# A change to a kernel

A Trainium2 kernel in Tile. Each change is traced through the code before it is run; then its result is given, and at the end why.

## The inputs

From the reference program:

~~~python
D_MODEL = 1024
BATCH = 1
SEQ = 512
DEPTH = 1
HEAD_DIM = 64
BLK = 128
RMS_EPS = 1e-6
NSA_HEADS = 8
NSA_KV_GROUPS = 2
NSA_CMP_LEN = 32
NSA_CMP_STRIDE = 16
NSA_CMP_HIDDEN = 256
NSA_SLC_LEN = 64
NSA_N_SEL = 16
NSA_WINDOW = 512
DIL_CONFIGS = ((128, 1), (512, 4), (2048, 16))
DIL_HEADS_PER_GROUP = 4
DIL_HEADS = DIL_HEADS_PER_GROUP * len(DIL_CONFIGS)
D_FF = ((8 * D_MODEL // 3 + 127) // 128) * 128
Q_NSA = NSA_HEADS * HEAD_DIM
KV_NSA = NSA_KV_GROUPS * HEAD_DIM
GATE_NSA = NSA_HEADS * 3
QKV_DIL = DIL_HEADS * HEAD_DIM
IN_DIM = Q_NSA + 6 * KV_NSA + GATE_NSA + 3 * QKV_DIL + 2 * D_MODEL
DIL_OUT = DIL_HEADS_PER_GROUP * HEAD_DIM
kernel_name = "hybrid_nsa_dilated_macaron_block"
_drawn_inputs = setup_inputs
def setup_inputs(seed: int = 0) -> dict:
    key = jax.random.key(seed)
    ks = iter(jax.random.split(key, 32))
    def w(shape, fan_in):
        return jax.random.normal(next(ks), (DEPTH,) + shape, jnp.float32) * fan_in ** -0.5
    def gain():
        return 1.0 + 0.01 * jax.random.normal(next(ks), (DEPTH, D_MODEL), jnp.float32)
    inp = {}
    inp["x"] = jax.random.normal(next(ks), (BATCH, SEQ, D_MODEL), jnp.float32)
    inp["ffn1_pre"] = gain()
    inp["ffn1_post"] = gain()
    inp["ffn1_w_gate"] = w((D_MODEL, D_FF), D_MODEL)
    inp["ffn1_w_up"] = w((D_MODEL, D_FF), D_MODEL)
    inp["ffn1_w_down"] = w((D_FF, D_MODEL), D_FF)
    inp["mix_pre"] = gain()
    inp["mix_post"] = gain()
    inp["w_in"] = w((D_MODEL, IN_DIM), D_MODEL)
    inp["nsa_pe_k"] = 0.1 * jax.random.normal(next(ks), (DEPTH, NSA_CMP_LEN, HEAD_DIM), jnp.float32)
    inp["nsa_w_ck1"] = w((NSA_CMP_LEN * HEAD_DIM, NSA_CMP_HIDDEN), NSA_CMP_LEN * HEAD_DIM)
    inp["nsa_w_ck2"] = w((NSA_CMP_HIDDEN, HEAD_DIM), NSA_CMP_HIDDEN)
    inp["nsa_pe_v"] = 0.1 * jax.random.normal(next(ks), (DEPTH, NSA_CMP_LEN, HEAD_DIM), jnp.float32)
    inp["nsa_w_cv1"] = w((NSA_CMP_LEN * HEAD_DIM, NSA_CMP_HIDDEN), NSA_CMP_LEN * HEAD_DIM)
    inp["nsa_w_cv2"] = w((NSA_CMP_HIDDEN, HEAD_DIM), NSA_CMP_HIDDEN)
    inp["w_nsa_o"] = w((Q_NSA, D_MODEL), Q_NSA)
    inp["w_dil_o"] = w((DIL_OUT, D_MODEL), DIL_OUT)
    inp["w_mix_out"] = w((D_MODEL, D_MODEL), D_MODEL)
    inp["ffn2_pre"] = gain()
    inp["ffn2_post"] = gain()
    inp["ffn2_w_gate"] = w((D_MODEL, D_FF), D_MODEL)
    inp["ffn2_w_up"] = w((D_MODEL, D_FF), D_MODEL)
    inp["ffn2_w_down"] = w((D_FF, D_MODEL), D_FF)
    return inp
def setup_inputs(seed=0):
    import zlib
    import numpy as np
    out = dict(_drawn_inputs(seed))
    spreads = {}
    factors = {'ffn1_pre': 6.258,
     'ffn1_post': 8.0,
     'mix_pre': 5.249,
     'mix_post': 47.695,
     'nsa_pe_k': 8.0,
     'ffn2_pre': 64.0,
     'ffn2_post': 64.0,
     'nsa_pe_v': 8.0}
    for name, (base, spread) in spreads.items():
        noise = np.random.default_rng([zlib.crc32(name.encode()), seed]).standard_normal(out[name].shape)
        drawn = base * np.exp(spread * noise) if base else spread * noise
        out[name] = __import__('jax').numpy.asarray(drawn.astype(out[name].dtype))
    for name, factor in factors.items():
        out[name] = (out[name] * factor).astype(out[name].dtype)
    return out
~~~

## The kernel

This version passes the check below. Parts that the changes do not touch are left out, as marked.

~~~python
from contextlib import ExitStack, nullcontext
import concourse.bass as bass
import concourse.tile as tile
from concourse import mybir
from concourse.masks import make_identity
F32 = mybir.dt.float32
F32R = mybir.dt.float32r
BF16 = mybir.dt.bfloat16
I32 = mybir.dt.int32
AF = mybir.ActivationFunctionType
OP = mybir.AluOpType
AX = mybir.AxisListType
PSUM = bass.MemoryType.PSUM
P = 128
D = 1024
S = 512
KT = D // P
NT = S // P
DFF = 2816
NF = DFF // P
MIX_TAIL = 8
POP = 3
BUSY = 4, 2, 5, 2, 4
GATES_AHEAD = 4
LAG = 2
EPS = 1e-6
NCMP = 31
FILL = 1e36
FLOOR = 1e32
C_Q, C_KC, C_VC, C_KS, C_VS, C_KW, C_VW, C_G = 0, 512, 640, 768, 896, 1024, 1152, 1280
C_QD, C_KD, C_VD, C_GA = 1304, 2072, 2840, 3608
SLOTS = dict(x=8, Q=4, KA=4, KB=4, V=4, CP=4, W=2, SP=11, PT=8, of=2, ring=3, CB=1, N=1, NN=3)
ACT_TAGS = dict(E=["Q"] * 4 + ["KA"] * 4 + ["KB"] * 4 + ["x"] * 8 + ["of"] * 2, X=["SP"] * 11,
                O=["PT"] * 8 + ["W"] * 2 + ["CB"], Y=["CP"] * 4 + ["V"] * 2)
SPLIT_TAGS = dict(X=["Q"] * 4 + ["KA"] * 2, O=["V"] * 2 + ["KA"] * 2 + ["KB"] * 4 + ["SP"] * 11 + ["PT"] * 3,
                  Y=["PT"] * 5 + ["W"] * 2 + ["CB"] + ["Q"] * 4)
T_TAGS = ["NN"] * 3 + ["N"] + ["PT"] * 8 + ["CB"]
STRASSEN = range(2, NF // 2), range(1, NF // 2)
AHEAD = {0: 10}
DEFER = 0, 1, 2, 9, 10
HELD = 4, 7, 10
SUM_TAGS = {2: ["KB"] * 4, 3: ["x"] * 4, 4: ["V"] * 4, 5: ["x"] * 4, 6: ["V"] * 4, 7: ["of"] * 2 + ["V"] * 2,
            8: ["of"] * 2 + ["V"] * 2, 9: ["KB"] * 4}
STEPS = (2, 2, 2), (4, 2)
EARLY = 5
HOLD_TAGS = ["W"] * 2 + ["Q"] * 4 + ["KA"] * 2 + ["V"] * 2 + ["CB", "ring"]
PS_BUFS = dict(S=3, T=2, V=1, F=2)
PS_TAGS = [t for t in PS_BUFS for _ in range(PS_BUFS[t])]
WHOLE = "VV", "xx"
OPEN = ("SS", "TT", "SS", "FF")
AFTER_FFN, AFTER_MIX = ("SS", "FF", "SS", "TT"), ("SS", "TT", "FF", "SV")
class Layer:
    def __init__(self, ctx, tc, a):
        self.tc, self.nc, self.a = tc, tc.nc, a
        self.pool = ctx.enter_context(tc.tile_pool(name="sb", bufs=1))
        self.psum = ctx.enter_context(tc.tile_pool(name="ps", bufs=1, space=PSUM))
        self.nps = 0
        self.whole = {}
        self.consts()
    def slot(self, tag, dt=F32, shape=(P, S)):
        return self.pool.tile(list(shape), dt, name=tag + "_s", tag=tag, bufs=SLOTS[tag])
    def sbt(self, tag, shape, dt=F32, bufs=1):
        return self.pool.tile(list(shape), dt, name=tag + "_t", tag=tag, bufs=bufs)
    def bank(self, tag=None):
        if tag is None:
            tag = PS_TAGS[self.nps % 8]
            self.nps += 1
        return self.psum.tile([P, S], F32, name="pb_" + tag, tag="p" + tag, bufs=PS_BUFS[tag])
    def consts(self):
        nc, a = self.nc, self.a
        self.ident = self.sbt("ident", [P, P])
        make_identity(nc, self.ident)
        self.mhalf = self.sbt("mhalf", [P, 1])
        nc.vector.memset(self.mhalf, -0.5)
    def raw(self, src, shape):
        r = self.pool.tile([P] + list(shape), F32, name="raw", tag="raw", bufs=3)
        self.nc.sync.dma_start(r, src)
        return r
    def wpair(self, shape):
        n = 1
        for s in shape:
            n *= s
        out = []
        for tag in ("whi", "wlo"):
            w = self.pool.tile([P, 1024], F32R, name=tag, tag=tag, bufs=3)[:, :n]
            if len(shape) == 2:
                w = w.rearrange("p (a b) -> p a b", b=shape[1])
            out.append(w)
        return out
    def split(self, dsthi, dstlo, src, behind=None):
        if behind is None:
            self.last_cast = self.nc.scalar.copy(dsthi, src).ins
        else:
            with self.tc.issue_after(behind[0]):
                self.last_cast = self.nc.scalar.copy(dsthi, src).ins
            with self.tc.issue_after(behind[1]):
                self.last_rest = self.nc.vector.tensor_sub(dstlo, src, dsthi.bitcast(F32)).ins
            return
        self.last_rest = self.nc.vector.tensor_sub(dstlo, src, dsthi.bitcast(F32)).ins
    def wslots(self, src, tag, behind=None):
        out = [], []
        for h in range(2):
            w = [self.slot(tag, F32R).rearrange("p (k f) -> p k f", k=4) for _ in range(2)]
            self.split(w[0], w[1], src[:, 4 * h:4 * h + 4], behind if h else None)
            for o, v in zip(out, w):
                o.extend(v[:, k] for k in range(4))
        return out
    def ktiles(self, w):
        return [[v[:, k] for k in range(KT)] for v in w]
    def wsplit(self, src, shape, behind=None):
        hi, lo = self.wpair(shape)
        self.split(hi, lo, src, behind)
        return hi, lo
    def mm3(self, out, lhi, llo, rhi, rlo, start, stop, skip=False):
        mm = self.nc.tensor.matmul
        mm(out, lhi, rhi, start=start, stop=False, skip_group_check=skip)
        mm(out, lhi, rlo, start=False, stop=False, skip_group_check=skip)
        mm(out, llo, rhi, start=False, stop=stop, skip_group_check=skip)
    def meansq(self, src, n, f=1.0, junk=None):
        if junk is None:
            junk = self.sbt("junk", [P, S], BF16)
        s = self.sbt("ss", [P, 1], bufs=8)
        self.nc.scalar.activation(junk[:, :n], src, AF.Square, scale=f * D ** -0.5, accum_out=s)
        return s
    def rstd(self, parts, f=1.0):
        nc = self.nc
        eps = f * f * EPS
        v = self.sbt("rs", [P, 1], bufs=4)
        if len(parts) == 2:
            nc.vector.tensor_scalar(v, parts[0], parts[1], eps, op0=OP.add, op1=OP.add)
        else:
            nc.vector.tensor_scalar(v, parts[0], eps, None, op0=OP.add)
        r = self.sbt("rs2", [P, 1], bufs=4)
        nc.gpsimd.tensor_tensor(out=r, in0=v, in1=self.mhalf, op=OP.pow)
        return r
    def gains(self, vecs):
        out = []
        for v in vecs:
            gs = [self.slot("CP") for _ in range(2)] if v is not None else None
            for h in range(2 if gs else 0):
                self.nc.sync.dma_start(gs[h], v[h * S:(h + 1) * S].partition_broadcast(P))
            out.append(gs)
        return out
    def row_spread(self, v, tags):
        nc = self.nc
        ones = self.sbt("ones", [1, P])
        nc.vector.memset(ones, 1.0)
        out = []
        for h in range(2):
            row = self.slot("SP")[0:1]
            nc.scalar.dma_start(row, v[h * S:(h + 1) * S].unsqueeze(0))
            b = self.bank(tags[h])
            nc.tensor.matmul(b, ones, row, start=True, stop=True)
            out.append(b)
        return out
    def new_xT(self):
        self.xht = self.sbt("xh", [P, KT, S], F32R)
        self.xlt = self.sbt("xl", [P, KT, S], F32R)
        self.xh = [self.xht[:, k] for k in range(KT)]
        self.xl = [self.xlt[:, k] for k in range(KT)]
    def squares(self, t):
        return [self.meansq(x, S) for x in self.x[2 * t:2 * t + 2]]
    def new_whole(self, half):
        self.whole[half] = [[self.slot(tag).rearrange("p (k c) -> p k c", k=2) for _ in range(2)] for tag in WHOLE[half]]
    def norm_steps(self, t, pre, tags, whole=False):
        nc = self.nc
        xn = self.sbt("tmp", [P, D], bufs=2)
        c = slice(t * P, (t + 1) * P)
        xh, xl = self.xht, self.xlt
        pt = {}
        def scale(h, r):
            hc = slice(h * S, (h + 1) * S)
            nc.vector.scalar_tensor_tensor(xn[:, hc], self.x[2 * t + h], r, pre[h], op0=OP.mult, op1=OP.mult)
        def transpose(h):
            pt[h] = self.bank(tags[h])
            for j in range(4):
                nc.tensor.transpose(pt[h][:, j * P:(j + 1) * P], xn[:, (4 * h + j) * P:(4 * h + j + 1) * P], self.ident)
        def cast(h):
            self.last_cast = nc.scalar.copy(xh[:, 4 * h:4 * h + 4, c], pt[h].rearrange("p (j c) -> p j c", j=4)).ins
        def rest(h):
            ks = slice(4 * h, 4 * h + 4)
            self.last_rest = nc.vector.tensor_sub(xl[:, ks, c], pt[h].rearrange("p (j c) -> p j c", j=4), xh[:, ks, c].bitcast(F32)).ins
        def full(h):
            if not whole:
                return
            if t % 2 == 0 and h == 0:
                self.new_whole(t // 2)
            for j in range(2):
                o = self.whole[t // 2][h][j][:, :, (t % 2) * P:(t % 2 + 1) * P]
                self.last_cast = nc.scalar.copy(o, pt[h][:, 2 * j * P:2 * (j + 1) * P].rearrange("p (j c) -> p j c", j=2)).ins
        return scale, transpose, cast, rest, full
    def norm_T(self, t, pre, tags, sq=None, r=None, whole=False):
        r = r or self.rstd(sq or self.squares(t))
        scale, transpose, cast, rest, full = self.norm_steps(t, pre, tags, whole)
        for h in range(2):
            scale(h, r)
        def transposes():
            for h in range(2):
                transpose(h)
                cast(h)
                rest(h)
            for h in range(2):
                full(h)
        return transposes
    def down(self, acts, wload, nk, tail, tags, post, finish):
        nc = self.nc
        gain = None
# ... lines 208 to 212 left out
            def mm(t, k, w):
                c = slice(t * P, (t + 1) * P)
                hi, lo = acts[k]
                self.mm3(banks[t], hi[:, c], lo[:, c], w[0], w[1], k == 0, k == nk - 1)
# ... lines 217 to 246 left out
    def ffn(self, n, wg, wu, wd, post, finish, xsrc, tags, nps, aside=None):
        nc = self.nc
        H = S // 2
        raws = {}
        first = {}
        def unit(m, f, slots=False):
            w = {"g": wg, "u": wu}[m]
            if self.pre_split:
                return self.pre_split.pop(0)
            if f % 2 == 0:
                raws[m] = self.raw(w[:, f * P:(f + 2) * P].rearrange("(k p) f -> p k f", p=P), [KT, 2 * P])
            src = raws[m][:, :, (f % 2) * P:(f % 2 + 1) * P]
            if slots:
                return self.wslots(src, "SP", (self.last_cast, self.last_update) if n else None)
            return self.ktiles(self.wsplit(src, [KT, P]))
        def mms(w, b, lo, hi):
            c = slice(lo, hi)
            for k in range(KT):
                self.mm3(b[:, c], w[0][k], w[1][k], self.xh[k][:, c], self.xl[k][:, c], lo + k == 0, k == KT - 1, lo > 0)
        def weight_sums(p):
            if n or p in AHEAD.values():
                return
            if p in SUM_TAGS:
                self.early_sums(p, wd, [self.slot(tag) for tag in SUM_TAGS[p]])
                return
            r = self.raw(wd[2 * p * P:(2 * p + 2) * P].rearrange("(e p) d -> p e d", p=P), [2, D])
            with self.tc.issue_after(self.last_rest):
                self.down_sums(*[r[:, e, h * S:(h + 1) * S] for e in range(2) for h in range(2)], p not in DEFER)
            nc.sync.dma_start(self.tdram[p], r.rearrange("p e (h d) -> p (e h) d", h=2))
        def block(src):
            return self.wsplit(src, [4, 2 * P])
        def product(b, w, rhs, start, stop):
            for j in range(2):
                o, c = slice(j * H, (j + 1) * H), slice(j * P, (j + 1) * P)
                for k in range(4):
                    self.mm3(b[:, o], w[0][:, k, c], w[1][:, k, c], rhs[0][k], rhs[1][k],
                             start and j + k == 0, stop and j == 1 and k == 3, True)
        def strassen(p):
            f = slice(2 * p * P, (2 * p + 2) * P)
            ab = []
            for h, order in ((0, (0, 1)), (1, (1, 0))):
                r = self.pool.tile([P, 2, 4, 2 * P], F32, name="raw", tag="raw", bufs=3)
                for i in order:
                    w = (wg, wu)[i]
                    self.last_raw = nc.sync.dma_start(r[:, i], w[h * S:(h + 1) * S, f].rearrange("(k p) f -> p k f", p=P)).ins
                ab.append((r[:, 0], r[:, 1]))
            (a11, a21), (a12, a22) = ab
            s1, s2 = [self.sbt("tmp", [P, 4, 2 * P], bufs=2) for _ in range(2)]
            x = [[[v[k][:, h * H:(h + 1) * H] for k in range(i, i + 4)] for v in (self.xh, self.xl)]
                 for i in (0, 4) for h in range(2)]
            b11, b21, b22 = x[0], x[2], x[3]
            t1, t2, t3, t4 = self.tsum
            banks = [self.bank() for _ in range(4)]
            r12, r21, r11, r7 = [banks[i] for i in ((0, 3, 1, 2) if (n, p) == (1, 2) else range(4))]
            def rest_sums():
                with self.tc.issue_after(self.last_rest):
                    for _ in range(min(2, len(sums))):
                        sums.pop(0)()
            nc.vector.tensor_add(s1, a21, a22)
            w = block(a11)
            nc.vector.tensor_sub(a21, a11, a21)
            product(r11, w, b11, True, False)
            w = block(a21)
            product(r7, w, t3, True, True)
            nc.vector.tensor_sub(s2, s1, a11)
            w = block(s2)
            nc.scalar.copy(r12, r11)
            product(r12, w, t2, False, False)
            w = block(a12)
            nc.vector.tensor_sub(s2, a12, s2)
# ... lines 317 to 349 left out
        E, X, Y = [], [], []
        sums = []
        def classical(f, act):
            bs = []
            for m in "gu":
                if (m, f) in first:
                    w, b = first[m, f]
# ... lines 357 to 365 left out
            if g == 0:
                sums.extend(self.token_sums())
            if 0 <= g < len(STEPS[n]):
                with self.tc.issue_after(self.last_rest):
                    for _ in range(STEPS[n][g]):
                        sums.pop(0)()
        c = slice(0, H), slice(H, S)
        for p in range(NF // 2):
# ... lines 374 to 376 left out
            else:
# ... lines 378 to 384 left out
                    self.early_sums(AHEAD[p], wd, [self.slot("KB") for _ in range(4)])
                if n == 0:
                    if p == 1:
                        with self.tc.issue_after(self.last_rest):
                            for _ in range(4):
                                sums.pop(0)()
                a11, a21, a12, a22 = ev[:, c[0]], ev[:, c[1]], od[:, c[0]], od[:, c[1]]
# ... lines 392 to 400 left out
            if p in STRASSEN[n]:
                for i, (o, e) in enumerate(((a12, a11), (a22, a21))):
                    nc.sync.dma_start(self.odram[p][:, c[i]], o)
                    self.split(hi[:, c[i]], lo[:, c[i]], e)
            else:
                nc.sync.dma_start(self.odram[p], od)
                self.split(hi, lo, ev)
            X.append(x)
            E.append((hi, lo))
        self.ffn_down(E, X, Y, wd, post, finish, xsrc, () if n else DEFER)
    def down_sums(self, b11, b12, b21, b22, last=True):
        for out, x, y in ((b11, b12, b11), (b12, b22, b12), (b22, b22, b11), (b21, b21, b22))[:3 + last]:
            self.nc.vector.tensor_sub(out, x, y)
    def early_sums(self, p, wd, places):
        blocks = [(i, h) for i in range(2) for h in range(2)]
        for (i, h), v in zip(blocks, places):
            with self.tc.issue_after(self.last_raw) if p in SUM_TAGS else nullcontext():
                self.nc.sync.dma_start(v, wd[(2 * p + i) * P:(2 * p + i + 1) * P, h * S:(h + 1) * S])
        with self.tc.issue_after(self.last_rest):
            self.down_sums(*places, p not in DEFER)
        for (i, h), v in zip(blocks, places):
            self.nc.sync.dma_start(self.tdram[p][:, 2 * i + h], v)
    def mixer_sums(self, p):
        wd = self.a["ffn2_w_down"][0]
        b = [self.slot("NN", F32, (P, D)) for _ in range(2)]
        for i, v in enumerate(b):
            self.nc.sync.dma_start(v, wd[(2 * p + i) * P:(2 * p + i + 1) * P])
        with self.tc.issue_after(self.last_rest):
            self.down_sums(*[v[:, h * S:(h + 1) * S] for v in b for h in range(2)])
        for i, v in enumerate(b):
            self.nc.sync.dma_start(self.tdram[p][:, 2 * i:2 * i + 2], v.rearrange("p (h d) -> p h d", h=2))
    def token_sums(self):
        nc = self.nc
        H = S // 2
        places = []
        for tag in T_TAGS:
            v = self.slot(tag, F32R, (P, D if tag == "NN" else S))
            places += [v[:, o:o + S] for o in range(0, v.shape[1], S)]
        joined = 0 not in self.whole
        if joined:
            self.new_whole(0)
        kept, self.whole = self.whole, {}
        self.tsum = [([], []) for _ in range(4)]
        steps = []
        for c in range(2):
            hi, lo = [[v.rearrange("p (k c) -> p k c", k=2) for v in g]
                      for g in (places[8 * c:8 * c + 4], places[8 * c + 4:8 * c + 8])]
            f1, f2, f3, f4 = whole = [kept[h][i][c] for i, h in ((0, 0), (1, 1), (0, 1), (1, 0))]
            for i in range(4):
                for o, v in zip(self.tsum[i], (hi[i], lo[i])):
                    o.extend(v[:, k] for k in range(2))
            def join(dst, i, c=c):
                ks = slice(4 * i + 2 * c, 4 * i + 2 * c + 2)
                nc.vector.tensor_add(dst, self.xht[:, ks, 0:H].bitcast(F32), self.xlt[:, ks, 0:H].bitcast(F32))
            def sub(dst, x, y):
                nc.vector.tensor_sub(dst, x, y)
            def parts(i, hi=hi, lo=lo, whole=whole):
                self.split(hi[i], lo[i], whole[i])
            def d1(f1=f1, f3=f3, join=join):
                if joined:
                    join(f1, 0)
                sub(f1, f3, f1)
            def d2(f1=f1, f2=f2, parts=parts):
                sub(f2, f2, f1)
                parts(1)
            def d3(f2=f2, f3=f3, parts=parts):
                sub(f3, f2, f3)
                parts(2)
            def d4(f2=f2, f4=f4, parts=parts):
                sub(f4, f4, f2)
                parts(3)
            steps.append((d1, d3, d2, lambda p=parts: p(0), d4, lambda f4=f4, join=join: join(f4, 1)))
        a, b = steps
        return [a[0], a[1], b[0], b[1], a[2], b[2], a[3], b[3]] + ([a[5], b[5]] if joined else []) + [a[4], b[4]]
    def ffn_down(self, E, X, Y, wd, post, finish, xsrc, defer):
        nc = self.nc
        NP = NF // 2
# ... lines 478 to 485 left out
        O = []
        parts = {"X": [], "O": [], "Y": []}
        def split_next(nm):
            src = {"X": X, "O": O, "Y": Y}[nm]
            i = len(parts[nm])
            if i == (NP if nm == "O" else len(src)):
                return
            if nm == "X" and i < KT:
                hi, lo = xh[:, i], xl[:, i]
            else:
                hi, lo = [self.slot(tags[nm].pop(0), F32R) for _ in range(2)]
            c = slice(0, 256) if nm == "Y" and i == len(src) - 1 else slice(0, S)
            self.split(hi[:, c], lo[:, c], src[i][:, c])
            parts[nm].append((hi, lo))
        def product(a, wname, banks, start, stop, side=None, tail=0, keep=None, between=None, pre=(), begin=0, end=NP):
            held = []
            def mm(t, k, w):
                hi, lo = a(k, t)
                self.mm3(banks[t], hi, lo, w[0], w[1], start and k == 0, stop and k == end - 1, True)
# ... lines 505 to 533 left out
        def half(lst, off):
            return lambda k, t: [v[:, off + t * P:off + (t + 1) * P] for v in lst[k]]
        def quarter(k, t):
            o = (k % 2) * 256 + t * P
            return [v[:, o:o + P] for v in parts["Y"][k // 2]]
# ... lines 539 to 543 left out
        def next_odd():
            if len(O) < NP:
                o = self.slot(ACT_TAGS["O"][len(O)])
                nc.sync.dma_start(o, self.odram[len(O)])
                O.append(o)
        for _ in range(4):
# ... lines 550 to 573 left out
        def held_sums(k):
            ks = slice(k, min(k + 2, EARLY))
            src = xl[:, ks].bitcast(F32)
            if defer:
                d4 = self.sbt("tmp", [P, 2, S], bufs=2)[:, 0:ks.stop - k]
                with self.tc.issue_after(self.last_rest):
                    nc.vector.tensor_sub(d4, xh[:, ks].bitcast(F32), src)
                src = d4
            self.split(xh[:, ks], xl[:, ks], src)
        todo = list(range(0, EARLY, 2))
        def side(k):
            split_next("Y")
            if defer and k in HELD:
                held_sums(todo.pop(0))
        product(half(parts["O"], 0), "B21", a, False, True, side)
        for k in todo:
            held_sums(k)
        self.pending = []
        ms = {}
        def scaled(t, h, y):
            ms[t, h] = self.meansq(y, S, 2.0)
            nc.vector.tensor_mul(y, y, gain[0][h])
        def update(t, ys, r=None):
            if r is None:
                r = self.rstd([ms[t, 0], ms[t, 1]], 2.0)
            for h in range(2):
                x = self.x[2 * t + h]
                nc.vector.scalar_tensor_tensor(x, ys[h], r, x, op0=OP.mult, op1=OP.add)
# ... lines 602 to 611 left out
        def between():
            scaled(2, 0, c[0])
            r = self.rstd([ms[2, 0], ms[2, 1]], 2.0)
            while self.pending:
                self.pending.pop(0)()
            update(2, (c[0], c22[0]), r)
        product(half(parts["O"], 256), "T4", c, False, True, None, NP - EARLY, list(HOLD_TAGS), between,
                [(k, (xh[:, i], xl[:, i])) for i, k in enumerate(defer or range(EARLY))],
                *((3, NP - 2) if defer else (EARLY, NP)))
# ... lines 621 to 626 left out
    def wcols(self, segs):
        w = self.a["w_in"][0]
        n = sum(s[1] for s in segs)
        r = self.pool.tile([P, KT, n], F32, name="raw", tag="raw", bufs=3)
        o = 0
        for c, m in segs:
            self.nc.sync.dma_start(r[:, :, o:o + m], w[:, c:c + m].rearrange("(k p) f -> p k f", p=P))
            o += m
        return r
    def proj_T(self, src, bank=None, part=None, w=None):
        if w is None:
            w = [[v[:, k] for k in range(KT)] for v in self.wsplit(src, [KT, P])]
        if bank is None:
            bank = self.bank("F")
        c = slice(*(part or (0, S)))
        for k in range(KT):
            self.mm3(bank[:, c], w[0][k], w[1][k], self.xh[k][:, c], self.xl[k][:, c], k == 0, k == KT - 1)
        return bank, w
# ... lines 645 to 657 left out
    def q_parts(self, b, perm):
        nc = self.nc
        q0, q1 = self.slot("Q", F32R), self.slot("Q", F32R)
        nc.scalar.mul(q0[0:64], perm(b[0:64]), 0.125)
        nc.scalar.mul(q1[64:128], perm(b[64:128]), 0.125)
        nc.vector.scalar_tensor_tensor(q0[64:128], perm(b[0:64]), 0.125, q0[0:64].bitcast(F32), op0=OP.mult, op1=OP.subtract)
        nc.vector.scalar_tensor_tensor(q1[0:64], perm(b[64:128]), 0.125, q1[64:128].bitcast(F32), op0=OP.mult, op1=OP.subtract)
        return q0, q1
    def scores(self, out, q, ka, kb, half, qc, kc):
        mm = self.nc.tensor.matmul
        mm(out, q[:, qc], ka[:, kc], start=True, stop=False)
        mm(out, q[:, qc], kb[half][:, kc], start=False, stop=True)
    def softmax_rows(self, p, s, w, st_m, st_d):
        nc = self.nc
        nc.vector.tensor_tensor_reduce(p, s, w, -1.0, FLOOR, OP.add, OP.min, st_m)
        nc.scalar.activation(p, p, AF.Exp, bias=st_m, scale=-1.0, accum_out=st_d)
# ... lines 674 to 687 left out
    def positions(self):
        nc = self.nc
        pe = self.slot("SP")
        nc.sync.dma_start(pe[0:16, 0:P], self.a["nsa_pe_k"][0].rearrange("(j r) d -> j (r d)", r=2))
        nc.sync.dma_start(pe[16:32, 0:P], self.a["nsa_pe_v"][0].rearrange("(j r) d -> j (r d)", r=2))
        b = self.bank("V")
        nc.tensor.transpose(b[:, 0:32], pe[0:32, 0:P], self.ident[0:32, 0:32])
        self.pe = self.sbt("pe", [P, 2, 16])
        nc.vector.tensor_copy(self.pe, b[:, 0:32].rearrange("p (a j) -> p a j", a=2))
    def block_rows(self, b):
        nc = self.nc
        kc = [self.slot("SP") for _ in range(2)]
        for g in range(2):
            rows = b[64 * g:64 * g + 64]
            nc.scalar.copy(kc[g][0:64], rows)
            nc.vector.tensor_copy(kc[g][64:128, 0:S - 1], rows[:, 1:S])
        return kc
# ... lines 705 to 720 left out
    def w_cmp(self, which):
        return self.a["nsa_w_ck1" if which == 0 else "nsa_w_cv1"][0].rearrange("(j p) n -> p j n", p=P)
    def hidden_early(self, which):
        r = self.raw(self.w_cmp(which)[:, 0:8], [8, 256])
        out = []
        for i in range(0, 8, 2):
            hi, lo = [self.slot("x", F32R).rearrange("p (j n) -> p j n", j=2) for _ in range(2)]
            self.split(hi, lo, r[:, i:i + 2])
            out.extend((hi[:, j], lo[:, j]) for j in range(2))
        return out
# ... lines 731 to 745 left out
    def gelu(self):
        nc = self.nc
        m = 2 * NCMP
        x, u1 = self.slot("SP")[0:m], self.slot("SP")[0:m]
        nc.scalar.copy(x, self.hid[64:64 + m])
        nc.vector.tensor_add(x, self.hid[0:m], x)
        nc.scalar.activation(u1, x, AF.Square)
        nc.vector.tensor_scalar(u1, u1, 0.044715, 1.0, op0=OP.mult, op1=OP.add)
        nc.vector.tensor_mul(u1, u1, x)
        nc.scalar.activation(u1, u1, AF.Tanh, scale=0.7978845608028654)
        nc.vector.scalar_tensor_tensor(u1, u1, 1.0, x, op0=OP.add, op1=OP.mult)
        return u1
    def compressed(self, u1):
# ... lines 759 to 767 left out
        hi, lo = [v.rearrange("p (c b) -> p c b", b=32)[:, :, 0:NCMP] for v in hs]
        nc.scalar.mul(hi, src, 0.5)
        nc.vector.scalar_tensor_tensor(lo, src, 0.5, hi.bitcast(F32), op0=OP.mult, op1=OP.subtract)
# ... lines 771 to 788 left out
        for half, v in enumerate(self.vcs):
            nc.gpsimd.memset(v.bitcast(F32), 0.0)
            rows = slice(32 * half, 32 * half + 32)
            self.split(v[rows, 0:64], v[rows, 64:128], o[rows])
            far = slice(64 + 32 * half, 96 + 32 * half)
            nc.scalar.copy(v[far], v[rows].bitcast(F32))
    def v_weights(self, n=280):
        nc = self.nc
        ws = []
        w = self.a["w_in"][0].rearrange("(k p) f -> p k f", p=P)
        for k0, nk in ((0, 3), (3, 3), (6, 2)):
            r = self.pool.tile([P, nk, n], F32, name="raw", tag="raw", bufs=3)
            o = 0
            for c, m in ((C_VS, P), (C_VW, P), (C_G, 24)):
                nc.sync.dma_start(r[:, :, o:o + m], w[:, k0:k0 + nk, c:c + m])
                o += m
            ws.append(self.wsplit(r, [nk, n]))
        return ws
    def v_nsa(self, ws, n=280):
# ... lines 808 to 811 left out
        def mms(t, ks):
            c = slice(t * P, (t + 1) * P)
            for k in ks:
                w = ws[k // 3]
                self.mm3(bs[t][:, 0:n], self.xh[k][:, c], self.xl[k][:, c], w[0][:, k % 3], w[1][:, k % 3], k == 0, k == KT - 1)
# ... lines 817 to 832 left out
    def gated(self, d, n, g):
        nc = self.nc
        nc.vector.tensor_scalar(d, d, 1e-30, None, op0=OP.max)
        nc.vector.reciprocal(d, d)
        nc.vector.tensor_mul(d, d, g)
# ... lines 838 to 868 left out
    PLACE = {3: (0, 0), 2: (1, 0), 0: (1, 384), 1: (2, 0)}
    TPLACE = {0: (0, 0), 1: (1, 0), 3: (1, 384), 2: (2, 0)}
# ... lines 871 to 912 left out
    def hb_values(self, probs, br, half, out, first):
        for kk in range(NT):
            v = self.vn[kk][:, 2 * br + half].rearrange("p h d -> p (h d)")
            for pi, pp in enumerate(probs[kk]):
                self.nc.tensor.matmul(out[:, kk * P:S], v, pp, start=first and kk == 0 and pi == 0, stop=False,
                                      skip_group_check=True)
    def fold(self, dst, half, top, bot):
        nc = self.nc
        rows = slice(64 * half, 64 * half + 64)
        far, near = (bot, top) if half == 0 else (top, bot)
        nc.scalar.copy(dst[rows], far)
        nc.vector.tensor_add(dst[rows], near, dst[rows])
# ... lines 925 to 999 left out
    def merge_unit(self, u):
        if u % 2 == 0:
            self.mraw = self.wcols([(C_GA + u * P, 2 * P)])
        b, _ = self.proj_T(self.mraw[:, :, (u % 2) * P:(u % 2 + 1) * P])
        s = self.slot("ring")
        self.nc.scalar.copy(s, b)
        self.nc.sync.dma_start(self.gdram[u], s)
# ... lines 1007 to 1113 left out
        def keep(b, g, t):
            v = self.slot(vtags[4 * g + t], F32R).rearrange("p (n h d) -> p n h d", n=4, h=2)
            src = b.rearrange("p (n d) -> p n d", n=4)
            nc.scalar.copy(v[:, :, 0], src)
            nc.vector.tensor_sub(v[:, :, 1], src, v[:, :, 0].bitcast(F32))
            return v
# ... lines 1120 to 1143 left out
        def value(g, t, hh):
            return vt[g][t][:, hh].rearrange("p h d -> p (h d)")
# ... lines 1146 to 1192 left out
        items = [(hh, g) for hh in range(4) for g in range(3)]
# ... lines 1194 to 1213 left out
            def close(hh=hh, acc=acc, of=of):
                self.fold(of, hh % 2, acc[0:64], acc[64:128])
                if hh % 2 == 1:
                    hi, lo = [self.slot("W" if hh == 1 else "CP", F32R) for _ in range(2)]
                    self.split(hi, lo, of)
                    self.dh.append(hi)
                    self.dl.append(lo)
# ... lines 1221 to 1225 left out
    def mixer(self, post, finish):
# ... lines 1227 to 1231 left out
        units, pairs = iter(range(16)), iter(range(NF // 2))
        def fill(n, sums=True):
            def f():
                for _ in range(n):
                    u = next(units, None)
                    if u is not None:
                        self.merge_unit(u)
                        p = next(pairs, None) if sums else None
                        if p is not None:
                            self.mixer_sums(p)
            return f
        count = [0]
        def fill_half():
            count[0] += 1
            if count[0] % 3 == 2:
                fill(1, False)()
# ... lines 1248 to 1252 left out
        behind = self.last_exp, self.last_cast
# ... lines 1254 to 1256 left out
        wn = a["w_nsa_o"][0].rearrange("(h i p) n -> h p i n", h=2, p=64)
        ytags = [t for t in ("PT", "Q", "KA", "V") for _ in range(SLOTS[t])]
        ys, gates = [], []
        def load_gates(d):
            if d < KT:
                gates.append([self.slot("KB" if d < 2 else "SP") for _ in range(2)])
                for g, u in zip(gates[d], (d, 8 + d)):
                    nc.sync.dma_start(g, self.gdram[u])
        for d in range(GATES_AHEAD):
            load_gates(d)
        for d in range(KT):
            if d % 2 == 0:
                r = self.pool.tile([P, 4, 256], F32, name="raw", tag="raw", bufs=3)
                for h in range(2):
                    nc.sync.dma_start(r[64 * h:64 * h + 64], wn[h][:, :, d * P:(d + 2) * P])
                w = self.wsplit(r, [4, 256], self.dil_split[3, 2] if d == 2 else None)
                if d % 4 == 0:
                    rd = self.raw(wd[:, :, d * P:(d + 4) * P], [2, 512]) if d else early_wd
                    w_d = self.wsplit(rd, [2, 512])
            b1, b2 = self.bank(), self.bank()
# ... lines 1277 to 1282 left out
            load_gates(d + GATES_AHEAD)
            g1, g2 = gates[d]
            for g, b in ((g1, b1), (g2, b2)):
                with self.tc.issue_after(behind[d > 1]):
                    nc.scalar.activation(g, g, AF.Sigmoid)
                nc.vector.tensor_mul(g, g, b)
            nc.vector.tensor_add(g1, g1, g2)
            hi, lo = self.slot(ytags[2 * d], F32R), self.slot(ytags[2 * d + 1], F32R)
            self.split(hi, lo, g1)
            ys.append((hi, lo))
        wm = a["w_mix_out"][0]
        raw = {}
        def wload(d, k0):
            if k0 % 4 == 0:
                raw["r"] = self.raw(wm[k0 * P:(k0 + 4) * P, d * S:(d + 1) * S].rearrange("(a p) d -> p a d", p=P), [4, S])
            return raw["r"][:, k0 % 4:k0 % 4 + 2]
        self.load_x(self.xdram)
        self.down(ys, wload, KT, MIX_TAIL, ["SP"] * 11 + ["CB"] + ["KB"] * 4, post, finish)
    def load_x(self, src):
        self.x = []
        for t in range(NT):
            for h in range(2):
                x = self.slot("x")
                self.nc.sync.dma_start(x, src[t * P:(t + 1) * P, h * S:(h + 1) * S])
                self.x.append(x)
    def run(self, out):
# ... lines 1309 to 1314 left out
        def lx(t):
            for h in range(2):
                nc.sync.dma_start(self.x[2 * t + h], a["x"][0][t * P:(t + 1) * P, h * S:(h + 1) * S])
        ET = mybir.EngineType
        w1 = {"g": a["ffn1_w_gate"][0], "u": a["ffn1_w_up"][0]}
        self.pre_raw = {n: self.pool.tile([P, KT, 2 * P], F32, name="raw", tag="raw", bufs=3) for n in "gu"}
        def lw(n, i, k0=0, k1=KT):
            c = slice(i * P, (i + 1) * P)
            nc.sync.dma_start(self.pre_raw[n][:, k0:k1, c],
                              w1[n][k0 * P:k1 * P, c].rearrange("(k p) f -> p k f", p=P))
        lx(0)
# ... lines 1326 to 1328 left out
        def keep_busy(n):
            for i in range(n):
                nc.tensor.transpose(idle[:, (i % 4) * P:(i % 4 + 1) * P], self.ident, self.ident)
        with self.tc.manual_schedule(engines={ET.Activation, ET.DVE, ET.PE}):
            keep_busy(BUSY[0])
            g = self.row_spread(a["ffn1_pre"][0], "FF")
            keep_busy(BUSY[1])
            junk = self.pre_raw["g"].rearrange("p k f -> p (k f)")[:, 0:S // 2].bitcast(BF16)
            sq = self.meansq(self.x[0], S, 1.0, junk)
            lw("g", 0, 0, 4)
# ... lines 1339 to 1351 left out
            def whi(k):
                nc.scalar.copy(hi[:, k:k + 4], src[:, k:k + 4])
            def wlo(k):
                nc.vector.tensor_sub(lo[:, k:k + 4], src[:, k:k + 4], hi[:, k:k + 4].bitcast(F32))
# ... lines 1356 to 1386 left out
        self.pending = [t2, t3]
        def boundary(post, pre, store, tags=None, whole=False):
            def load():
                return self.gains((post, pre))
            def finish(t, gain, r=None):
                if store is not None:
                    for h in range(2):
                        nc.sync.dma_start(store[t * P:(t + 1) * P, h * S:(h + 1) * S], self.x[2 * t + h])
                if pre is not None:
                    if t == 0:
                        self.new_xT()
                    self.pending.append(self.norm_T(t, gain, tags[t], r=r, whole=whole))
            return load, finish
        self.ffn(0, a["ffn1_w_gate"][0], a["ffn1_w_up"][0], a["ffn1_w_down"][0],
                 *boundary(a["ffn1_post"][0], a["mix_pre"][0], self.xdram, AFTER_FFN), a["x"][0], "TTSV", 6, self.distances)
        self.mixer(*boundary(a["mix_post"][0], a["ffn2_pre"][0], self.x2dram, AFTER_MIX, True))
        self.ffn(1, a["ffn2_w_gate"][0], a["ffn2_w_up"][0], a["ffn2_w_down"][0],
                 *boundary(a["ffn2_post"][0], None, out), self.x2dram, "TTFS", 3)
_INS = ['x', 'ffn1_pre', 'ffn1_post', 'ffn1_w_gate', 'ffn1_w_up', 'ffn1_w_down',
# ... lines 1406 to 1408 left out
def build(tc, *aps):
    with ExitStack() as ctx:
        layer = Layer(ctx, tc, dict(zip(_INS, aps)))
        layer.run(aps[len(_INS)][0])
def kernel(**inputs):
    import numpy as np
    import concourse.bacc as bacc
    from concourse.bass_utils import run_bass_kernel_spmd
    nc = bacc.Bacc("TRN2", target_bir_lowering=False, num_devices=1, dynamic_dma_scratch_size=256)
    arrays, args = {}, []
    for name in _INS:
        a = np.ascontiguousarray(inputs[name])
        arrays[f"in_{name}_dram"] = a
        args.append(nc.dram_tensor(f"in_{name}_dram", a.shape, mybir.dt.from_np(a.dtype), kind="ExternalInput").ap())
    args.append(nc.dram_tensor("out_0_dram", (1, S, D), F32, kind="ExternalOutput").ap())
    with tile.TileContext(nc) as tc:
        build(tc, *args)
    r = run_bass_kernel_spmd(nc, [arrays], core_ids=[0])
    return r.results[0]["out_0_dram"]
~~~

## The check

Each version is built for the chip and then run in the instruction-level simulator with its race detector on. The run must end, and the outputs must be finite and agree with the reference within bounds. A version can fail by a data race, a semaphore race, a deadlock, NaN or inf, wrong values, a read of memory that it has not written, or a refusal by the build. The simulator fills memory that was never written with NaN and refuses most reads of bytes that still belong to an earlier tile. Tile gives a tile its slot at its first write; tiles of one tag take their slots in the order in which the code first writes them, while other ready work may be reordered; a deadlock over slots is found when the kernel is built. The race detector takes semaphore waits and drains, with what follows from them, as order. Queue order serves between TensorE's matmuls and transposes, except in the row-tile case below; on another engine it does not order a compute instruction's write after an earlier compute instruction's read, whatever the distance. It also counts as data races, when nothing orders them, two engines on one PSUM bank and 32-partition quadrant, reads included; two matmuls from different row tiles of one tiling mode into one bank and quadrant; and two Pool instructions in which different Q7 cores both read or both write the same 16 partitions, the cores being counted from each operand's start partition. A wait on an engine's compute instruction covers its earlier compute instructions. Most reads of SBUF or PSUM bytes last written under another tensor's name are refused, padding included.

## Change 1, to the kernel above

~~~diff
--- before.py
+++ after.py
@@ -1,3 +1,4 @@
+import re
 from contextlib import ExitStack, nullcontext
 import concourse.bass as bass
 import concourse.tile as tile
@@ -24,6 +25,9 @@
 GATES_AHEAD = 4
 LAG = 2
 EPS = 1e-6
+FOLLOWS = mybir.DependencyInfo(mybir.DependencyClass.NoSync, mybir.DependencyReason.DATA)
+ORDER = {}
+HOMES = {}
 NCMP = 31
 FILL = 1e36
 FLOOR = 1e32
@@ -56,16 +60,36 @@
         self.psum = ctx.enter_context(tc.tile_pool(name="ps", bufs=1, space=PSUM))
         self.nps = 0
         self.whole = {}
+        self.made = {}
         self.consts()
+    def behind(self, ins):
+        return nullcontext() if ORDER else self.tc.issue_after(ins)
+    def lay_order(self):
+        queues = {}
+        for i in self.nc.cur_bb.bb.instructions:
+            if not isinstance(i, (mybir.InstRegisterMove, mybir.InstTileManualSchedule, mybir.BassTilePoolBoundary)):
+                queues.setdefault(str(i.engine).split(".")[-1], []).append(i)
+        for name, text in ORDER.items():
+            runs = [[int(v) for v in (r + "+1").split("+")[:2]] for r in text.split()]
+            q = [queues[name][k] for a, n in runs for k in range(a, a + n)]
+            assert len(q) == len(set(i.name for i in q)) == len(queues[name]), (name, len(q), len(queues[name]))
+            for before, after in zip(q, q[1:]):
+                self.tc.add_manual_dep(after, before.name, FOLLOWS, reason="order")
+    def tile(self, pool, shape, dt, name, tag, bufs):
+        if tag in HOMES:
+            k = self.made.get(tag, 0)
+            self.made[tag] = k + 1
+            tag, bufs = tag + HOMES[tag][k], 1
+        return pool.tile(shape, dt, name=name, tag=tag, bufs=bufs)
     def slot(self, tag, dt=F32, shape=(P, S)):
-        return self.pool.tile(list(shape), dt, name=tag + "_s", tag=tag, bufs=SLOTS[tag])
+        return self.tile(self.pool, list(shape), dt, tag + "_s", tag, SLOTS[tag])
     def sbt(self, tag, shape, dt=F32, bufs=1):
-        return self.pool.tile(list(shape), dt, name=tag + "_t", tag=tag, bufs=bufs)
+        return self.tile(self.pool, list(shape), dt, tag + "_t", tag, bufs)
     def bank(self, tag=None):
         if tag is None:
             tag = PS_TAGS[self.nps % 8]
             self.nps += 1
-        return self.psum.tile([P, S], F32, name="pb_" + tag, tag="p" + tag, bufs=PS_BUFS[tag])
+        return self.tile(self.psum, [P, S], F32, "pb_" + tag, "p" + tag, PS_BUFS[tag])
     def consts(self):
         nc, a = self.nc, self.a
         self.ident = self.sbt("ident", [P, P])
@@ -73,7 +97,7 @@
         self.mhalf = self.sbt("mhalf", [P, 1])
         nc.vector.memset(self.mhalf, -0.5)
     def raw(self, src, shape):
-        r = self.pool.tile([P] + list(shape), F32, name="raw", tag="raw", bufs=3)
+        r = self.tile(self.pool, [P] + list(shape), F32, "raw", "raw", 3)
         self.nc.sync.dma_start(r, src)
         return r
     def wpair(self, shape):
@@ -82,7 +106,7 @@
             n *= s
         out = []
         for tag in ("whi", "wlo"):
-            w = self.pool.tile([P, 1024], F32R, name=tag, tag=tag, bufs=3)[:, :n]
+            w = self.tile(self.pool, [P, 1024], F32R, tag, tag, 3)[:, :n]
             if len(shape) == 2:
                 w = w.rearrange("p (a b) -> p a b", b=shape[1])
             out.append(w)
@@ -91,9 +115,9 @@
         if behind is None:
             self.last_cast = self.nc.scalar.copy(dsthi, src).ins
         else:
-            with self.tc.issue_after(behind[0]):
+            with self.behind(behind[0]):
                 self.last_cast = self.nc.scalar.copy(dsthi, src).ins
-            with self.tc.issue_after(behind[1]):
+            with self.behind(behind[1]):
                 self.last_rest = self.nc.vector.tensor_sub(dstlo, src, dsthi.bitcast(F32)).ins
             return
         self.last_rest = self.nc.vector.tensor_sub(dstlo, src, dsthi.bitcast(F32)).ins
@@ -125,13 +149,13 @@
     def rstd(self, parts, f=1.0):
         nc = self.nc
         eps = f * f * EPS
-        v = self.sbt("rs", [P, 1], bufs=4)
+        r = self.sbt("rs2", [P, 1], bufs=4)
         if len(parts) == 2:
-            nc.vector.tensor_scalar(v, parts[0], parts[1], eps, op0=OP.add, op1=OP.add)
+            v = self.sbt("rs", [P, 1], bufs=4)
+            nc.gpsimd.tensor_scalar(v, parts[0], eps, None, op0=OP.add)
+            nc.gpsimd.scalar_tensor_tensor(r, parts[1], v, self.mhalf, op0=OP.add, op1=OP.pow)
         else:
-            nc.vector.tensor_scalar(v, parts[0], eps, None, op0=OP.add)
-        r = self.sbt("rs2", [P, 1], bufs=4)
-        nc.gpsimd.tensor_tensor(out=r, in0=v, in1=self.mhalf, op=OP.pow)
+            nc.gpsimd.scalar_tensor_tensor(r, parts[0], eps, self.mhalf, op0=OP.add, op1=OP.pow)
         return r
     def gains(self, vecs):
         out = []
@@ -270,7 +294,7 @@
                 self.early_sums(p, wd, [self.slot(tag) for tag in SUM_TAGS[p]])
                 return
             r = self.raw(wd[2 * p * P:(2 * p + 2) * P].rearrange("(e p) d -> p e d", p=P), [2, D])
-            with self.tc.issue_after(self.last_rest):
+            with self.behind(self.last_rest):
                 self.down_sums(*[r[:, e, h * S:(h + 1) * S] for e in range(2) for h in range(2)], p not in DEFER)
             nc.sync.dma_start(self.tdram[p], r.rearrange("p e (h d) -> p (e h) d", h=2))
         def block(src):
@@ -285,7 +309,7 @@
             f = slice(2 * p * P, (2 * p + 2) * P)
             ab = []
             for h, order in ((0, (0, 1)), (1, (1, 0))):
-                r = self.pool.tile([P, 2, 4, 2 * P], F32, name="raw", tag="raw", bufs=3)
+                r = self.tile(self.pool, [P, 2, 4, 2 * P], F32, "raw", "raw", 3)
                 for i in order:
                     w = (wg, wu)[i]
                     self.last_raw = nc.sync.dma_start(r[:, i], w[h * S:(h + 1) * S, f].rearrange("(k p) f -> p k f", p=P)).ins
@@ -299,7 +323,7 @@
             banks = [self.bank() for _ in range(4)]
             r12, r21, r11, r7 = [banks[i] for i in ((0, 3, 1, 2) if (n, p) == (1, 2) else range(4))]
             def rest_sums():
-                with self.tc.issue_after(self.last_rest):
+                with self.behind(self.last_rest):
                     for _ in range(min(2, len(sums))):
                         sums.pop(0)()
             nc.vector.tensor_add(s1, a21, a22)
@@ -366,7 +390,7 @@
             if g == 0:
                 sums.extend(self.token_sums())
             if 0 <= g < len(STEPS[n]):
-                with self.tc.issue_after(self.last_rest):
+                with self.behind(self.last_rest):
                     for _ in range(STEPS[n][g]):
                         sums.pop(0)()
         c = slice(0, H), slice(H, S)
@@ -385,7 +409,7 @@
                     self.early_sums(AHEAD[p], wd, [self.slot("KB") for _ in range(4)])
                 if n == 0:
                     if p == 1:
-                        with self.tc.issue_after(self.last_rest):
+                        with self.behind(self.last_rest):
                             for _ in range(4):
                                 sums.pop(0)()
                 a11, a21, a12, a22 = ev[:, c[0]], ev[:, c[1]], od[:, c[0]], od[:, c[1]]
@@ -414,9 +438,9 @@
     def early_sums(self, p, wd, places):
         blocks = [(i, h) for i in range(2) for h in range(2)]
         for (i, h), v in zip(blocks, places):
-            with self.tc.issue_after(self.last_raw) if p in SUM_TAGS else nullcontext():
+            with self.behind(self.last_raw) if p in SUM_TAGS else nullcontext():
                 self.nc.sync.dma_start(v, wd[(2 * p + i) * P:(2 * p + i + 1) * P, h * S:(h + 1) * S])
-        with self.tc.issue_after(self.last_rest):
+        with self.behind(self.last_rest):
             self.down_sums(*places, p not in DEFER)
         for (i, h), v in zip(blocks, places):
             self.nc.sync.dma_start(self.tdram[p][:, 2 * i + h], v)
@@ -425,7 +449,7 @@
         b = [self.slot("NN", F32, (P, D)) for _ in range(2)]
         for i, v in enumerate(b):
             self.nc.sync.dma_start(v, wd[(2 * p + i) * P:(2 * p + i + 1) * P])
-        with self.tc.issue_after(self.last_rest):
+        with self.behind(self.last_rest):
             self.down_sums(*[v[:, h * S:(h + 1) * S] for v in b for h in range(2)])
         for i, v in enumerate(b):
             self.nc.sync.dma_start(self.tdram[p][:, 2 * i:2 * i + 2], v.rearrange("p (h d) -> p h d", h=2))
@@ -576,7 +600,7 @@
             src = xl[:, ks].bitcast(F32)
             if defer:
                 d4 = self.sbt("tmp", [P, 2, S], bufs=2)[:, 0:ks.stop - k]
-                with self.tc.issue_after(self.last_rest):
+                with self.behind(self.last_rest):
                     nc.vector.tensor_sub(d4, xh[:, ks].bitcast(F32), src)
                 src = d4
             self.split(xh[:, ks], xl[:, ks], src)
@@ -627,7 +651,7 @@
     def wcols(self, segs):
         w = self.a["w_in"][0]
         n = sum(s[1] for s in segs)
-        r = self.pool.tile([P, KT, n], F32, name="raw", tag="raw", bufs=3)
+        r = self.tile(self.pool, [P, KT, n], F32, "raw", "raw", 3)
         o = 0
         for c, m in segs:
             self.nc.sync.dma_start(r[:, :, o:o + m], w[:, c:c + m].rearrange("(k p) f -> p k f", p=P))
@@ -797,7 +821,7 @@
         ws = []
         w = self.a["w_in"][0].rearrange("(k p) f -> p k f", p=P)
         for k0, nk in ((0, 3), (3, 3), (6, 2)):
-            r = self.pool.tile([P, nk, n], F32, name="raw", tag="raw", bufs=3)
+            r = self.tile(self.pool, [P, nk, n], F32, "raw", "raw", 3)
             o = 0
             for c, m in ((C_VS, P), (C_VW, P), (C_G, 24)):
                 nc.sync.dma_start(r[:, :, o:o + m], w[:, k0:k0 + nk, c:c + m])
@@ -1266,7 +1290,7 @@
             load_gates(d)
         for d in range(KT):
             if d % 2 == 0:
-                r = self.pool.tile([P, 4, 256], F32, name="raw", tag="raw", bufs=3)
+                r = self.tile(self.pool, [P, 4, 256], F32, "raw", "raw", 3)
                 for h in range(2):
                     nc.sync.dma_start(r[64 * h:64 * h + 64], wn[h][:, :, d * P:(d + 2) * P])
                 w = self.wsplit(r, [4, 256], self.dil_split[3, 2] if d == 2 else None)
@@ -1283,7 +1307,7 @@
             load_gates(d + GATES_AHEAD)
             g1, g2 = gates[d]
             for g, b in ((g1, b1), (g2, b2)):
-                with self.tc.issue_after(behind[d > 1]):
+                with self.behind(behind[d > 1]):
                     nc.scalar.activation(g, g, AF.Sigmoid)
                 nc.vector.tensor_mul(g, g, b)
             nc.vector.tensor_add(g1, g1, g2)
@@ -1317,7 +1341,7 @@
                 nc.sync.dma_start(self.x[2 * t + h], a["x"][0][t * P:(t + 1) * P, h * S:(h + 1) * S])
         ET = mybir.EngineType
         w1 = {"g": a["ffn1_w_gate"][0], "u": a["ffn1_w_up"][0]}
-        self.pre_raw = {n: self.pool.tile([P, KT, 2 * P], F32, name="raw", tag="raw", bufs=3) for n in "gu"}
+        self.pre_raw = {n: self.tile(self.pool, [P, KT, 2 * P], F32, "raw", "raw", 3) for n in "gu"}
         def lw(n, i, k0=0, k1=KT):
             c = slice(i * P, (i + 1) * P)
             nc.sync.dma_start(self.pre_raw[n][:, k0:k1, c],
@@ -1329,7 +1353,7 @@
         def keep_busy(n):
             for i in range(n):
                 nc.tensor.transpose(idle[:, (i % 4) * P:(i % 4 + 1) * P], self.ident, self.ident)
-        with self.tc.manual_schedule(engines={ET.Activation, ET.DVE, ET.PE}):
+        with nullcontext() if ORDER else self.tc.manual_schedule(engines={ET.Activation, ET.DVE, ET.PE}):
             keep_busy(BUSY[0])
             g = self.row_spread(a["ffn1_pre"][0], "FF")
             keep_busy(BUSY[1])
@@ -1410,6 +1434,7 @@
     with ExitStack() as ctx:
         layer = Layer(ctx, tc, dict(zip(_INS, aps)))
         layer.run(aps[len(_INS)][0])
+        layer.lay_order()
 def kernel(**inputs):
     import numpy as np
     import concourse.bacc as bacc
~~~

### Trace

1. The diff, in its order.
   - `import re`; the names `FOLLOWS`, `ORDER = {}`, `HOMES = {}`; the counter `self.made = {}`.
   - `behind()` gives `nullcontext()` or `tc.issue_after(ins)`. `lay_order()` walks the instructions. `tile()` picks a tag and a count.
   - `slot`, `sbt`, `bank`, `raw` and `wpair` allocate through `self.tile`. Tags are those of the SBUF pool "sb" and the PSUM pool "ps".
   - `split` uses `self.behind`.
   - `rstd`: tags `rs`, `rs2`, shapes [P,1]; VectorE `tensor_scalar` plus Pool `tensor_tensor` pow become Pool `tensor_scalar` plus Pool `scalar_tensor_tensor`, or the latter alone.
   - `weight_sums`, `rest_sums`, `classical`, `p == 1`, `early_sums`, `mixer_sums`, `held_sums`: `self.behind`. `strassen`, `wcols`, `v_weights`, the mixer and `run`: tag `raw` through `self.tile`. The sigmoid gates: `self.behind`.
   - `manual_schedule` is made conditional on `ORDER`; `build` calls `layer.lay_order()`.

2. Module names. `FOLLOWS` builds `mybir.DependencyInfo(mybir.DependencyClass.NoSync, mybir.DependencyReason.DATA)`, a form of dependency that Tile accepts. `ORDER` and `HOMES` stay empty in every printed line. `import re` has no user and no effect.

3. Does a method named `tile` hide the module `tile`? A class attribute is reached only as `self.tile`. `kernel` says `tile.TileContext(nc)` at function level, which resolves to the module import. No conflict.

4. Does a method named `behind` clash with locals of that name? In `split` the parameter `behind` is a tuple and the call is `self.behind(behind[0])`, an attribute lookup. In the mixer `behind = self.last_exp, self.last_cast` is a local and the call is `self.behind(behind[d > 1])`. At d = 0 and 1 it takes `last_exp`, at d = 7 `last_cast`, as before. No printed line assigns `self.behind` or `self.tile`.

5. `behind()` with `ORDER` empty: `nullcontext() if ORDER else self.tc.issue_after(ins)` evaluates to the `issue_after` arm. Each edge is laid as before. In `early_sums`, `with self.behind(self.last_raw) if p in SUM_TAGS else nullcontext():` parses as one conditional. For p = 10 (through `AHEAD`) it is the null context; for p = 2 it is the edge to `last_raw`. Both match the old code.

6. `tile()` with `HOMES` empty: `if tag in HOMES` is false, so `pool.tile(shape, dt, name=name, tag=tag, bufs=bufs)` runs. Arguments checked per caller:
   - `slot("x")`: name "x_s", tag "x", 8.
   - `sbt("rs2")`: name "rs2_t", 4.
   - `bank("S")`: name "pb_S", tag "pS", 3, on `self.psum`.
   - `raw`: name and tag "raw", 3; `wpair`: [P, 1024], F32R, 3.
   - `strassen`: [P,2,4,256], 8 KiB a partition.
   - `pre_raw`: the dict comprehension in `run` uses `self`, an enclosing function local, which a comprehension can reach.
   All equal the old calls. `self.made = {}` stands before `self.consts()`, the first allocator. No space changes.

7. `manual_schedule`: the expression takes the old arm since `ORDER` is empty. The managed engines are Activation, DVE and PE. Calls of `rstd` inside the block (left out in part) now put one fewer instruction on DVE and one on Pool. Could this break the fixed order? The managed queues keep their traced order. The Pool result needs only ACT's `accum_out` and `mhalf`, both traced earlier, and its consumer is a later DVE `scalar_tensor_tensor`. The chain runs forward in trace order, so no cycle arises.

8. `rstd`, two parts, arithmetic. Old: v = p0 + p1 + eps, r = v^-0.5. New: `tensor_scalar(v, parts[0], eps, None, op0=OP.add)` gives p0 + eps; `scalar_tensor_tensor(r, parts[1], v, self.mhalf, op0=OP.add, op1=OP.pow)` gives (p1 + v) ^ mhalf. With positional order out, in0, scalar, in1, as in `scalar_tensor_tensor(xn[:, hc], self.x[2 * t + h], r, pre[h], ...)`, base and exponent are the right way round. Only one fp32 rounding moves. With f = 2, eps = 4e-6 goes with a mean square scaled by 4, as before.

9. `rstd`, one part: (p0 + eps) ^ mhalf. Same value as before. The first norm takes this or the two-part path according to `sq`; a list of length 1 or 2 decides, as before.

10. Operand legality. `ss`, `rs`, `rs2` and `mhalf` are all SBUF tiles from `sbt`, fp32, [128,1]. Pool cannot touch PSUM, and no operand here is in PSUM. `pow` already ran on this engine with `mhalf` as exponent. Whether a Pool `scalar_tensor_tensor` is accepted by the build is the one point the Trainium skill does not say; the scalar is an ordinary [P,1] pointer or an immediate. The mathematics needs no accumulator and no narrow dtype.

11. Is `v` written before it is read, on one engine? Pool writes `v` and the next Pool instruction reads it. GPSIMD Engine Reference of the Trainium skill says consecutive Pool instructions are not a barrier between different cores. Both operands start at partition 0, so core k writes and reads partitions 16k to 16k+15 only. Beyond that, Tile tracks the read after write of `v` and lays the semaphore wait. `mhalf` comes from `nc.vector.memset(self.mhalf, -0.5)` in `consts`, its only printed writer, under the same name.

12. Slot reuse. `r` is created before `v`, but they carry different tags and a slot is given at first write. `rs`, 4 slots: in two-part calls 0 to 3 the slots fill, call 4 waits for the Pool read of call 0, which precedes it. `ss`, 8 slots: the ninth `meansq` write on ACT waits for the Pool readers of the first; those need only ACT results already produced. For `scaled` and `update`, `ms[t,0]` and `ms[t,1]` are both ready before the call. In `between`, `ms[2, 1]` has its writer in left-out lines, unchanged by the diff. `rs2` readers stay on DVE. No new wait points backwards.

13. Neighbours on Pool: the `memset` of `self.vcs` and left-out work such as `distances`. The new instructions share no bytes with the memset. Two Pool reads of `mhalf` use the same start partition, so each core reads its own 16 partitions. No cross-core pair appears in these.

14. `lay_order()` with `ORDER` empty. It still walks `self.nc.cur_bb.bb.instructions`, tests three class names and reads `i.engine`. The final loop over `ORDER.items()` makes zero trips, so neither the assertion nor `add_manual_dep` runs. `queues` is discarded. A missing attribute would stop the build, but the names refer to things Tile makes itself (manual schedule, pool boundary), and nothing printed contradicts them. The call sits inside the `ExitStack`, after `run`; with `ORDER` empty it only reads.

15. Weighing. Everything but `rstd` reduces to the old behaviour with empty tables. The riskiest new access is Pool's read of `v` right after Pool writes it; it closes by equal start partitions in `nc.gpsimd.scalar_tensor_tensor(r, parts[1], v, self.mhalf, ...)` together with Tile's wait. The residual risk is a build refusal of that Pool form or of a name in `lay_order`. The forecast is a pass.

Verdict before the run: it passes the check (chance of passing: 86 in 100).

### Result

The version was refused by the build.

~~~text
ValueError: I-132: Engine Pool is invalid for TensorScalarPtr instruction. Must be DVE. A scalar_tensor_tensor runs only on the Vector engine (DVE), and the compiler refuses the program. Use nc.vector.scalar_tensor_tensor
  line 1450, in kernel: build(tc, *args)
  line 1436, in build: layer.run(aps[len(_INS)][0])
  line 1371, in run: r0 = self.rstd(sq0)
  line 156, in rstd: nc.gpsimd.scalar_tensor_tensor(r, parts[1], v, self.mhalf, op0=OP.add, op1=OP.pow)
~~~

## Trying a fix

The message refuses nc.gpsimd.scalar_tensor_tensor at line 156, reached from r0 = self.rstd(sq0) at line 1371: Pool is invalid for that TensorScalarPtr instruction, which must be DVE. Step 10 left this acceptance open. Change 1 set it off by fusing the last add and the pow into one scalar_tensor_tensor in rstd. The two-part branch is met first; the one-part branch has the same slip. The call to nc.gpsimd.tensor_scalar with immediate eps, one line earlier, had already returned. A repair has to compute the sum and its power without scalar_tensor_tensor on Pool. Moving the fused call to VectorE would put the pow there and drop the move to Pool, so plain Pool instructions replace it: tensor_scalar, tensor_tensor add for a second part, and the tensor_tensor pow of the kernel before the change.

~~~diff
--- before.py
+++ after.py
@@ -150,11 +150,10 @@
         nc = self.nc
         eps = f * f * EPS
+        v = self.sbt("rs", [P, 1], bufs=4)
+        nc.gpsimd.tensor_scalar(v, parts[0], eps, None, op0=OP.add)
+        if len(parts) == 2:
+            nc.gpsimd.tensor_tensor(out=v, in0=v, in1=parts[1], op=OP.add)
         r = self.sbt("rs2", [P, 1], bufs=4)
-        if len(parts) == 2:
-            v = self.sbt("rs", [P, 1], bufs=4)
-            nc.gpsimd.tensor_scalar(v, parts[0], eps, None, op0=OP.add)
-            nc.gpsimd.scalar_tensor_tensor(r, parts[1], v, self.mhalf, op0=OP.add, op1=OP.pow)
-        else:
-            nc.gpsimd.scalar_tensor_tensor(r, parts[0], eps, self.mhalf, op0=OP.add, op1=OP.pow)
+        nc.gpsimd.tensor_tensor(out=r, in0=v, in1=self.mhalf, op=OP.pow)
         return r
     def gains(self, vecs):
~~~

No scalar_tensor_tensor is left on Pool, and the pow has the form that passed before. Tags rs and rs2 keep four slots each, so space does not grow. All operands are [P,1] SBUF tiles from partition 0, so each core keeps its partitions and Tile orders the accesses to v. The open risks are a later refusal of the Pool tensor_scalar and a fault in lay_order, which the first run never reached. A pass is likelier. Chance of passing: 84 in 100.

The patched version passed the check.

The pass confirms that the build takes Pool `tensor_scalar` with an immediate and `tensor_tensor` add, and that `lay_order()` with an empty `ORDER` does no harm; the patched version was not run on a chip. The patch cures the fault and keeps the additions off VectorE. It gives up the fusion: a two-part call now issues three Pool instructions, a one-part call two. Both branches are mended, and no other printed place has the slip.

## Why change 1 failed

The deciding rule comes from the message: a `scalar_tensor_tensor` runs only on the Vector engine. It concerns the instruction and its engine, whatever the operands and ALU ops. Before the change, `rstd` added with `nc.vector.tensor_scalar` and gave Pool only the `tensor_tensor` pow, which the build accepts there. The one-part branch had the same slip and was not reached.

On a chip. The build refuses this version, so no program exists and nothing reaches a chip.

The trace in hindsight. Step 10 went wrong. It left open whether the build takes a Pool `scalar_tensor_tensor`, yet went on from ordinary operands and from a pow that "already ran on this engine". That pow was a `tensor_tensor`, a different instruction. Step 15 named the refusal as a residual risk and still forecast a pass.

The printed code gave a warning, not a proof: every `scalar_tensor_tensor` printed in the passing kernel is on `nc.vector`. The rule itself has to be known from the builder.

Step 9 left the path of the first norm open; the traceback shows the two-part branch. Step 7's count for Pool does not fit that branch: its code issues two Pool instructions where the old code issued one. Steps 5, 6 and 14, on the empty `ORDER` and `HOMES`, agree with the pass of the patched version, which keeps those lines. Steps 11 to 13 argued about a fused instruction that never ran; the pass covers the patched instructions instead.

To carry over. When a change moves a VectorE instruction to Pool, check that this very instruction is allowed on Pool; legal operands and another Pool instruction with the same ALU op do not show it. A `scalar_tensor_tensor` must stay on `nc.vector`.
